# Mamba2 chunk jobs: prefetched double-buffered decay tiles, reordered ScalarE and GpSimd work, and new PSUM placement for the inter-chunk output

A Trainium2 kernel in Tile, reviewed for correctness before it was run.

## The reference

~~~python
import math
import jax, jax.numpy as jnp
from jax import lax
import numpy as np
D_MODEL = 1024
BATCH = 1
SEQ = 256
DEPTH = 2
HEAD_DIM = 64
BLOCK = 128
RMS_EPS = 1e-6
SWA_Q_HEADS = 8
SWA_KV_HEADS = 2
SWA_WINDOW = 128
FOX_HEADS = 8
SSM_EXPAND = 2
SSM_D_INNER = SSM_EXPAND * D_MODEL
SSM_HEAD_DIM = 64
SSM_HEADS = SSM_D_INNER // SSM_HEAD_DIM
SSM_GROUPS = 4
SSM_STATE = 128
SSM_CONV = 4
SSM_CHUNK = 128
D_FF = 2816
N_ATTN_LAYERS = (DEPTH + 1) // 2
N_SSM_LAYERS = DEPTH // 2
SWA_Q_W = SWA_Q_HEADS * HEAD_DIM
SWA_KV_W = SWA_KV_HEADS * HEAD_DIM
FOX_W = FOX_HEADS * HEAD_DIM
ATTN_SPLITS = np.cumsum([SWA_Q_W, SWA_KV_W, SWA_KV_W, FOX_W, FOX_W, FOX_W]).tolist()
ATTN_IN_W = SWA_Q_W + 2 * SWA_KV_W + 3 * FOX_W + FOX_HEADS
ATTN_OUT_W = SWA_Q_W + FOX_W
SSM_BC_W = SSM_GROUPS * SSM_STATE
SSM_CONV_W = SSM_D_INNER + 2 * SSM_BC_W
SSM_IN_W = SSM_D_INNER + SSM_CONV_W + SSM_HEADS
kernel_name = "hybrid_swa_fox_mamba2_macaron"
def rmsnorm(x, g):
    xf = x.astype(jnp.float32)
    y = xf * lax.rsqrt(jnp.mean(xf * xf, axis=-1, keepdims=True) + RMS_EPS)
    return (y * g.astype(jnp.float32)).astype(x.dtype)
def swiglu(x, w_gate, w_up, w_down):
    return (jax.nn.silu(x @ w_gate) * (x @ w_up)) @ w_down
def sliding_window_sink_attention(q, k, v, sinks):
    b, s, hq, d = q.shape
    nb = s // BLOCK
    g = hq // SWA_KV_HEADS
    f32 = jnp.float32
    qb = q.astype(f32).reshape(b, nb, BLOCK, SWA_KV_HEADS, g, d)
    def with_prev(t):
        tb = t.astype(f32).reshape(b, nb, BLOCK, SWA_KV_HEADS, d)
        prev = jnp.pad(tb, ((0, 0), (1, 0), (0, 0), (0, 0), (0, 0)))[:, :-1]
        return jnp.concatenate([prev, tb], axis=2)
    kc, vc = with_prev(k), with_prev(v)
    scores = jnp.einsum('bnqkgd,bnskd->bnkgqs', qb, kc) * (d ** -0.5)
    qpos = jnp.arange(BLOCK)[:, None] + BLOCK
    kpos = jnp.arange(2 * BLOCK)[None, :]
    rel = qpos - kpos
    in_window = (rel >= 0) & (rel < SWA_WINDOW)
    blk = jnp.arange(nb)[:, None, None]
    valid_key = (blk * BLOCK + kpos[None] - BLOCK) >= 0
    mask = in_window[None] & valid_key
    scores = jnp.where(mask[None, :, None, None], scores, -jnp.inf)
    sink = sinks.astype(f32).reshape(1, 1, SWA_KV_HEADS, g, 1, 1)
    m = jnp.maximum(jnp.max(scores, axis=-1, keepdims=True), sink)
    p = jnp.exp(scores - m)
    denom = jnp.sum(p, axis=-1, keepdims=True) + jnp.exp(sink - m)
    o = jnp.einsum('bnkgqs,bnskd->bnkgqd', p, vc) / denom
    o = o.transpose(0, 1, 4, 2, 3, 5).reshape(b, s, hq * d)
    return o.astype(q.dtype)
def forgetting_attention(q, k, v, log_f):
    b, s, h, d = q.shape
    nb = s // BLOCK
    f32 = jnp.float32
    cum_f = jnp.cumsum(log_f, axis=1)
    kh = k.astype(f32).transpose(0, 2, 1, 3)
    vh = v.astype(f32).transpose(0, 2, 1, 3)
    f_k = cum_f.transpose(0, 2, 1)
    qb = q.astype(f32).reshape(b, nb, BLOCK, h, d).transpose(1, 0, 3, 2, 4)
    f_q = cum_f.reshape(b, nb, BLOCK, h).transpose(1, 0, 3, 2)
    kpos = jnp.arange(s)
    scale = d ** -0.5
    def one_block(args):
        qi, fqi, i = args
        sc = jnp.einsum('bhqd,bhsd->bhqs', qi, kh) * scale + fqi[..., None] - f_k[:, :, None, :]
        qpos = i * BLOCK + jnp.arange(BLOCK)
        sc = jnp.where(kpos[None, :] <= qpos[:, None], sc, -jnp.inf)
        p = jax.nn.softmax(sc, axis=-1)
        return jnp.einsum('bhqs,bhsd->bhqd', p, vh)
    o = lax.map(one_block, (qb, f_q, jnp.arange(nb)))
    return o.transpose(1, 0, 3, 2, 4).reshape(b, s, h * d).astype(q.dtype)
def attention_mixer(u, w_in, forget_bias, swa_q_norm, swa_k_norm, swa_sinks,
                    fox_q_norm, fox_k_norm, w_out):
    b, s, _ = u.shape
    proj = u @ w_in
    qa, ka, va, qf, kf, vf, fl = jnp.split(proj, ATTN_SPLITS, axis=-1)
    qa = rmsnorm(qa.reshape(b, s, SWA_Q_HEADS, HEAD_DIM), swa_q_norm)
    ka = rmsnorm(ka.reshape(b, s, SWA_KV_HEADS, HEAD_DIM), swa_k_norm)
    va = va.reshape(b, s, SWA_KV_HEADS, HEAD_DIM)
    o_a = sliding_window_sink_attention(qa, ka, va, swa_sinks)
    qf = rmsnorm(qf.reshape(b, s, FOX_HEADS, HEAD_DIM), fox_q_norm)
    kf = rmsnorm(kf.reshape(b, s, FOX_HEADS, HEAD_DIM), fox_k_norm)
    vf = vf.reshape(b, s, FOX_HEADS, HEAD_DIM)
    log_f = jax.nn.log_sigmoid(fl.astype(jnp.float32) + forget_bias.astype(jnp.float32))
    o_b = forgetting_attention(qf, kf, vf, log_f)
    return jnp.concatenate([o_a, o_b], axis=-1) @ w_out
def causal_depthwise_conv(x, w, bias):
    k, c = w.shape
    out = lax.conv_general_dilated(
        x, w[:, None, :].astype(x.dtype), window_strides=(1,), padding=((k - 1, 0),),
        dimension_numbers=('NWC', 'WIO', 'NWC'), feature_group_count=c)
    return out + bias
def ssd_chunked(xs, dt, a, b_in, c_in):
    bsz, s, h, p = xs.shape
    g, n = b_in.shape[2], b_in.shape[3]
    r = h // g
    nc, l = s // SSM_CHUNK, SSM_CHUNK
    f32 = jnp.float32
    xd = (xs.astype(f32) * dt[..., None]).reshape(bsz, nc, l, g, r, p)
    ad = (dt * a).reshape(bsz, nc, l, g, r).transpose(0, 3, 4, 1, 2)
    bc = b_in.astype(f32).reshape(bsz, nc, l, g, n)
    cc = c_in.astype(f32).reshape(bsz, nc, l, g, n)
    a_cs = jnp.cumsum(ad, axis=-1)
    causal = jnp.tril(jnp.ones((l, l), dtype=bool))
    seg = a_cs[..., :, None] - a_cs[..., None, :]
    decay_in = jnp.exp(jnp.where(causal, seg, -jnp.inf))
    cb = jnp.einsum('bclgn,bcsgn->bgcls', cc, bc)
    y_diag = jnp.einsum('bgrcls,bcsgrp->bclgrp', cb[:, :, None] * decay_in, xd)
    decay_to_end = jnp.exp(a_cs[..., -1:] - a_cs).transpose(0, 3, 4, 1, 2)
    states = jnp.einsum('bclgn,bclgrp->cbgrpn', bc, xd * decay_to_end[..., None])
    chunk_decay = jnp.exp(a_cs[..., -1]).transpose(3, 0, 1, 2)
    def step(hstate, inp):
        st, dec = inp
        return hstate * dec[..., None, None] + st, hstate
    h0 = jnp.zeros((bsz, g, r, p, n), f32)
    _, h_prev = lax.scan(step, h0, (states, chunk_decay))
    decay_from_start = jnp.exp(a_cs).transpose(0, 3, 4, 1, 2)
    y_off = jnp.einsum('bclgn,cbgrpn->bclgrp', cc, h_prev) * decay_from_start[..., None]
    return (y_diag + y_off).reshape(bsz, s, h, p)
def mamba2_mixer(u, w_in, conv_w, conv_b, dt_bias, a_log, d_skip, norm_g, w_out):
    b, s, _ = u.shape
    f32 = jnp.float32
    proj = u @ w_in
    z, xbc, dt = jnp.split(proj, [SSM_D_INNER, SSM_D_INNER + SSM_CONV_W], axis=-1)
    xbc = jax.nn.silu(causal_depthwise_conv(xbc, conv_w, conv_b))
    xs, b_in, c_in = jnp.split(xbc, [SSM_D_INNER, SSM_D_INNER + SSM_BC_W], axis=-1)
    dt = jax.nn.softplus(dt.astype(f32) + dt_bias.astype(f32))
    a = -jnp.exp(a_log.astype(f32))
    xs = xs.reshape(b, s, SSM_HEADS, SSM_HEAD_DIM)
    y = ssd_chunked(xs, dt, a,
                    b_in.reshape(b, s, SSM_GROUPS, SSM_STATE),
                    c_in.reshape(b, s, SSM_GROUPS, SSM_STATE))
    y = y + d_skip.astype(f32)[:, None] * xs.astype(f32)
    y = y.reshape(b, s, SSM_D_INNER) * jax.nn.silu(z.astype(f32))
    yg = y.reshape(b, s, SSM_GROUPS, SSM_D_INNER // SSM_GROUPS)
    yg = yg * lax.rsqrt(jnp.mean(yg * yg, axis=-1, keepdims=True) + RMS_EPS)
    y = yg.reshape(b, s, SSM_D_INNER) * norm_g.astype(f32)
    return y.astype(u.dtype) @ w_out
def setup_inputs(seed: int = 0) -> dict:
    key = jax.random.key(seed)
    ks = iter(jax.random.split(key, 40))
    f32 = jnp.float32
    def nrm(shape, scale):
        return jax.random.normal(next(ks), shape, f32) * scale
    def gain(shape):
        return 1.0 + nrm(shape, 0.02)
    def uni(shape, lo, hi):
        return jax.random.uniform(next(ks), shape, f32, minval=lo, maxval=hi)
    L, NA, NS = DEPTH, N_ATTN_LAYERS, N_SSM_LAYERS
    dt0 = jnp.exp(uni((NS, SSM_HEADS), math.log(1e-3), math.log(1e-1)))
    return {
        "x": nrm((BATCH, SEQ, D_MODEL), 1.0),
        "ffn1_norm": gain((L, D_MODEL)),
        "ffn1_w_gate": nrm((L, D_MODEL, D_FF), D_MODEL ** -0.5),
        "ffn1_w_up": nrm((L, D_MODEL, D_FF), D_MODEL ** -0.5),
        "ffn1_w_down": nrm((L, D_FF, D_MODEL), D_FF ** -0.5),
        "mix_norm": gain((L, D_MODEL)),
        "ffn2_norm": gain((L, D_MODEL)),
        "ffn2_w_gate": nrm((L, D_MODEL, D_FF), D_MODEL ** -0.5),
        "ffn2_w_up": nrm((L, D_MODEL, D_FF), D_MODEL ** -0.5),
        "ffn2_w_down": nrm((L, D_FF, D_MODEL), D_FF ** -0.5),
        "attn_w_in": nrm((NA, D_MODEL, ATTN_IN_W), D_MODEL ** -0.5),
        "attn_forget_bias": uni((NA, FOX_HEADS), 2.0, 5.0),
        "swa_q_norm": gain((NA, HEAD_DIM)),
        "swa_k_norm": gain((NA, HEAD_DIM)),
        "swa_sinks": nrm((NA, SWA_Q_HEADS), 0.5),
        "fox_q_norm": gain((NA, HEAD_DIM)),
        "fox_k_norm": gain((NA, HEAD_DIM)),
        "attn_w_out": nrm((NA, ATTN_OUT_W, D_MODEL), ATTN_OUT_W ** -0.5),
        "ssm_w_in": nrm((NS, D_MODEL, SSM_IN_W), D_MODEL ** -0.5),
        "ssm_conv_w": nrm((NS, SSM_CONV, SSM_CONV_W), SSM_CONV ** -0.5),
        "ssm_conv_b": nrm((NS, SSM_CONV_W), 0.02),
        "ssm_dt_bias": dt0 + jnp.log(-jnp.expm1(-dt0)),
        "ssm_a_log": jnp.log(uni((NS, SSM_HEADS), 1.0, 16.0)),
        "ssm_d_skip": gain((NS, SSM_HEADS)),
        "ssm_norm": gain((NS, SSM_D_INNER)),
        "ssm_w_out": nrm((NS, SSM_D_INNER, D_MODEL), SSM_D_INNER ** -0.5),
    }
def reference(x, ffn1_norm, ffn1_w_gate, ffn1_w_up, ffn1_w_down, mix_norm,
              ffn2_norm, ffn2_w_gate, ffn2_w_up, ffn2_w_down,
              attn_w_in, attn_forget_bias, swa_q_norm, swa_k_norm, swa_sinks,
              fox_q_norm, fox_k_norm, attn_w_out,
              ssm_w_in, ssm_conv_w, ssm_conv_b, ssm_dt_bias, ssm_a_log,
              ssm_d_skip, ssm_norm, ssm_w_out):
    h = x
    for layer in range(DEPTH):
        h = h + 0.5 * swiglu(rmsnorm(h, ffn1_norm[layer]),
                             ffn1_w_gate[layer], ffn1_w_up[layer], ffn1_w_down[layer])
        u = rmsnorm(h, mix_norm[layer])
        i = layer // 2
        if layer % 2 == 0:
            h = h + attention_mixer(u, attn_w_in[i], attn_forget_bias[i],
                                    swa_q_norm[i], swa_k_norm[i], swa_sinks[i],
                                    fox_q_norm[i], fox_k_norm[i], attn_w_out[i])
        else:
            h = h + mamba2_mixer(u, ssm_w_in[i], ssm_conv_w[i], ssm_conv_b[i],
                                 ssm_dt_bias[i], ssm_a_log[i], ssm_d_skip[i],
                                 ssm_norm[i], ssm_w_out[i])
        h = h + 0.5 * swiglu(rmsnorm(h, ffn2_norm[layer]),
                             ffn2_w_gate[layer], ffn2_w_up[layer], ffn2_w_down[layer])
    return h
_first_inputs = setup_inputs
def setup_inputs(seed=0):
    import zlib
    import numpy as np
    out = dict(_first_inputs(seed))
    spreads = {}
    factors = {'ffn1_norm': 3.668,
     'ffn2_norm': 4.887,
     'swa_q_norm': 8.0,
     'swa_k_norm': 8.0,
     'swa_sinks': 8.0,
     'fox_q_norm': 8.0,
     'fox_k_norm': 8.0,
     'ssm_conv_b': 2.892,
     'ssm_d_skip': 7.844,
     'ssm_norm': 4.393}
    for name, (base, spread) in spreads.items():
        noise = np.random.default_rng([zlib.crc32(name.encode()), seed]).standard_normal(out[name].shape)
        drawn = base * np.exp(spread * noise) if base else spread * noise
        out[name] = __import__('jax').numpy.asarray(drawn.astype(out[name].dtype))
    for name, factor in factors.items():
        out[name] = (out[name] * factor).astype(out[name].dtype)
    return out
_narrow_inputs = setup_inputs
def setup_inputs(seed=0):
    out = dict(_narrow_inputs(seed))
    wider = {'swa_sinks': 12.0, 'ssm_a_log': 3.34, 'ssm_d_skip': 10.14, 'ssm_norm': 7.4}
    for name, times in wider.items():
        mean = out[name].mean()
        out[name] = (mean + times * (out[name] - mean)).astype(out[name].dtype)
    return out
_drawn_inputs = setup_inputs
def setup_inputs(seed=0):
    import zlib
    import numpy as np
    out = dict(_drawn_inputs(seed))
    spreads = {}
    factors = {'swa_sinks': 5.628}
    for name, (base, spread) in spreads.items():
        noise = np.random.default_rng([zlib.crc32(name.encode()), seed]).standard_normal(out[name].shape)
        drawn = base * np.exp(spread * noise) if base else spread * noise
        out[name] = __import__('jax').numpy.asarray(drawn.astype(out[name].dtype))
    for name, factor in factors.items():
        out[name] = (out[name] * factor).astype(out[name].dtype)
    return out
~~~

## The kernel before

This version passed the check below.

Parts that the change does not touch are left out, as marked.

~~~python
from contextlib import ExitStack, nullcontext
import concourse.bass as bass
import concourse.tile as tile
from concourse import mybir
from concourse.masks import make_identity
from concourse._compat import with_exitstack
F32 = mybir.dt.float32
F32R = mybir.dt.float32r
AF = mybir.ActivationFunctionType
ALU = mybir.AluOpType
AX = mybir.AxisListType
P = 128
S = 256
D = 1024
KT = D // P
DFF = 2816
NFT = DFF // P
HD = 64
EPS = 1e-6
BIG = 1.0e30
NB = 8
RAW = 4
PF = 4
TAIL = 4
L_N0, L_N1, L_NX = 6.5, 3.0, 16.5
HIGH = 300
WARM = 6
CONV = 0
L_HEAD, L_FG, L_SM, L_PT = 7.0, 20.0, 5.0, 2.5
L_DT, L_GATE, L_S0, L_S1, L_S2, L_S3, L_SD = 18.0, 7.0, 2.0, 6.0, 1.0, 2.0, 6.0
WIN = 3
C_FL = 0
C_DT = C_FL + KT * 32
C_CW = C_DT + KT * 32
C_CB = C_CW + 24 * 4
C_QA = C_CB + 24
C_KA = C_QA + 1
C_QF = C_KA + 1
C_KF = C_QF + 1
C_FB = C_KF + 1
C_DB = C_FB + 1
C_AL = C_DB + 1
NSM = C_AL + 1
HK = NFT - 2
DOWN = [(c, k) for k0, k1 in ((0, HK), (HK, NFT)) for c in range(2) for k in range(k0, k1)]
START = [(b, k) for k in range(KT - 2) for b in range(4)]
START += [(b, k) for b in range(4) for k in range(KT - 2, KT)]
DOWN += [(c, k) for c in range(2, KT) for k in range(NFT)]
class Weights:
    def __init__(self, nc, raw, hl, src):
        self.nc, self.raw, self.hl, self.src = nc, raw, hl, src
        self.n = src.shape[0]
        self.loaded = self.split = self.next = self.freed = 0
        self.raws, self.parts = {}, {}
    def load(self, upto):
        while self.loaded < min(upto, self.n):
            t = self.raw.tile([P, 1024], F32, tag="raw", name="raw")
            if self.loaded:
                self.nc.sync.dma_start(t, self.src[self.loaded])
            self.raws[self.loaded] = t
            self.loaded += 1
    def convert(self):
        u = self.split
        self.load(u + RAW)
        w = self.raws.pop(u)
        hi = self.hl.tile([P, 1024], F32R, tag="hi", name="hi")
        lo = self.hl.tile([P, 1024], F32R, tag="lo", name="lo")
        self.split += 1
        self.parts[u] = (hi, lo)
        n = 1024 if u > 1 else 512 if u else 256
        for c in range(0, 1024, n):
            if c == 512:
                yield
            cs = slice(c, c + n)
            self.nc.scalar.copy(hi[:, cs], w[:, cs])
            self.nc.vector.tensor_tensor(lo[:, cs], w[:, cs], hi[:, cs].bitcast(F32), ALU.subtract)
        yield
    def ahead(self, upto):
        upto = min(upto, self.freed + NB, self.n)
# ... lines 80 to 82 left out
    def take(self):
# ... lines 84 to 86 left out
        assert u < self.split
        return self.parts.pop(u)
    def free(self, n=1):
        self.freed += n
@with_exitstack
def tile_trunk(ctx, tc, x, wp, sm, gains, ssm_norm, sinks, dskip, out):
    nc = tc.nc
    V, A, G, T = nc.vector, nc.scalar, nc.gpsimd, nc.tensor
    cp = ctx.enter_context(tc.tile_pool(name="cp", bufs=1))
    raw = ctx.enter_context(tc.tile_pool(name="rawp", bufs=RAW))
    hl = ctx.enter_context(tc.tile_pool(name="hlp", bufs=NB))
    st = ctx.enter_context(tc.tile_pool(name="stp", bufs=4))
    ps = ctx.enter_context(tc.tile_pool(name="psp", bufs=4, space=bass.MemoryType.PSUM))
    pt = ctx.enter_context(tc.tile_pool(name="ptp", bufs=2, space=bass.MemoryType.PSUM))
    pb_ = ctx.enter_context(tc.tile_pool(name="pbp", bufs=2, space=bass.MemoryType.PSUM))
    dr = ctx.enter_context(tc.tile_pool(name="drp", bufs=1, space=bass.MemoryType.DRAM))
    def bank():
        return ps.tile([P, 512], F32, tag="mm", name="mm")
    def sbank():
        return pb_.tile([P, 512], F32, tag="sb", name="sb")
    def tbank():
        return pt.tile([P, 512], F32, tag="tp", name="tp")
    h = cp.tile([P, KT, S], F32, name="h")
    gn = cp.tile([P, 6 * KT], F32, name="gn")
    smt = cp.tile([P, NSM], F32, name="smt")
    W = Weights(nc, raw, hl, wp)
    nc.scalar.dma_start(gn, gains)
    W.load(1)
    for c0, c1 in ((0, 256), (256, 1024)):
        nc.sync.dma_start(W.raws[0][:, c0:c1], wp[0, :, c0:c1])
    for k0, k1 in ((0, 1), (1, 2), (2, 4), (4, 6), (6, 8)):
        nc.scalar.dma_start(h[:, k0:k1, :], x[:, k0:k1, :])
    W.load(RAW)
    idle = cp.tile([P, P], F32, name="idle")
# ... lines 121 to 124 left out
    ident = cp.tile([P, P], F32, name="ident")
    make_identity(nc, ident)
    mhalf = cp.tile([P, 8], F32, name="mhalf")
    V.memset(mhalf, -0.5)
    one2 = cp.tile([P, 2], F32, name="one2")
    V.memset(one2, 1.0)
    A.activation(one2, one2, AF.Copy)
    xhl = cp.tile([P, KT, 2, S], F32R, name="xhl")
# ... lines 133 to 135 left out
    def step(g):
        try:
            due[g] = now[0] + (next(g) or 0.0)
        except StopIteration:
            if g in bg:
# ... lines 141 to 158 left out
    def split_evac(dh, dl, src):
        i = A.copy(dh, src)
        V.tensor_tensor(dl, src, dh.bitcast(F32), ALU.subtract)
        return i
    def rstd_of(ssq, n, add=None):
        r = st.tile([P, n], F32, tag="rstd", name="rstd")
        if add is None:
            G.tensor_scalar(r, ssq, EPS, None, ALU.add)
        else:
            G.tensor_scalar(r, ssq, add, EPS, ALU.add, ALU.add)
        G.tensor_tensor(r, r, mhalf[:, 0:n], ALU.pow)
        return r
    sqa = cp.tile([P, S], F32, name="sqa")
    rn = {}
    def refresh(k, norm, sq=True):
        g = gn[:, norm * KT + k : norm * KT + k + 1]
        i = A.activation(xh[:, k, :], h[:, k, :], AF.Copy, scale=g)
        V.scalar_tensor_tensor(xl[:, k, :], h[:, k, :], g, xh[:, k, :].bitcast(F32),
                               ALU.mult, ALU.subtract)
        if sq:
            squares(k)
        return i
    def squares(k):
        q = cp.tile([P, S], F32, tag="sq", name="sqb", bufs=3) if k else sqa
        A.activation(q, h[:, k, :], AF.Square, scale=1.0 / 32.0)
        if k:
            G.tensor_tensor(sqa, sqa, q, ALU.add)
    def norm_job(high=HIGH):
# ... lines 187 to 192 left out
        with tc.high_priority(offset=high) if high else nullcontext():
            r = st.tile([P, 2], F32, tag="rn", name="rn")
            V.tensor_scalar(r, b[:, 0:4:2], EPS, None, ALU.add)
            G.tensor_tensor(r, r, mhalf[:, 0:2], ALU.pow)
        yield L_N1
        b = tbank()
        for t in range(2):
            T.matmul(b[:, t * P : (t + 1) * P], r[:, t : t + 1].broadcast_to([P, P]), ident,
                     start=True, stop=True)
        with tc.high_priority(offset=high) if high else nullcontext():
            rB = cp.tile([P, S], F32, tag="rB", name="rB", bufs=2)
            A.copy(rB, b[:, 0:S])
        rn[0], rn[1] = r, rB
        yield
    def post_norm(delay=L_N0, high=HIGH):
        j = norm_job(high)
        post(j, delay=delay)
        return j
    def rb2():
        return rn[1][:, None, :].broadcast_to([P, 2, S])
    def pairs(acc):
        return acc.rearrange("p (k c) -> p k c", k=2)
    def mm_a(acc, sh, sl_, wh, wl, start, stop):
        T.matmul(acc, sh, wh, start=start, stop=False)
# ... lines 217 to 222 left out
    def chunk(nk=2, nu=4):
        accs = [bank(), bank()]
        n = 1024 // nk
        for j in range(nu):
# ... lines 227 to 235 left out
            W.free()
        return accs
    def pair_t(first=False):
        acc = bank()
        us = [None, None]
        runs = [(0, 0, 6), (1, 0, 6), (0, 6, 8), (1, 6, 8)] if first else [(0, 0, 8), (1, 0, 8)]
        for q, k0, k1 in runs:
            if us[q] is None:
# ... lines 244 to 251 left out
            if k1 == KT:
                W.free()
        return acc
    def proj_out(order, hi_of, lo_of, norm, before=None):
        accs = [bank() for _ in range(4)]
        n = len(order)
        def mm(u, i, b):
# ... lines 259 to 275 left out
        for b in range(4):
            for q, i in enumerate(range(n - TAIL, n)):
                mm(us[q], i, b)
                if b == 3:
                    W.free()
            with tc.high_priority(offset=HIGH):
                hv = h[:, 2 * b : 2 * b + 2, :].rearrange("p k c -> p (k c)")
                V.tensor_tensor(hv, accs[b], hv, ALU.add)
                refresh(2 * b, norm)
                refresh(2 * b + 1, norm)
        return post_norm()
    def run(u, blocks):
        def cut(j):
            return slice(j * P, (j + 1) * P)
        for acc, j, m, first, _ in blocks:
            T.matmul(acc, u[0][:, cut(j)], m.rearrange("p e c -> p (e c)"), start=first, stop=False)
# ... lines 292 to 298 left out
    def ffn(nj, norm, ready=3):
        with tc.tile_pool(name="ffp", bufs=1, reuse_waits="tile") as fp:
            ht = fp.tile([P, NFT, 2, S], F32R, name="ht")
            def total(acc, tag):
                b_ = fp.tile([P, S], F32, tag="lo" + tag, name="lo" + tag, bufs=2)
                A.copy(b_, acc[:, S : 2 * S])
                t_ = fp.tile([P, S], F32, tag="sum" + tag, name="sum" + tag, bufs=4)
                V.tensor_tensor(t_, acc[:, 0:S], b_, ALU.add)
                return t_
            def gate(s_):
                V.tensor_tensor(s_, s_, rn[1], ALU.mult)
                A.activation(s_, s_, AF.Silu)
                V.tensor_tensor(s_, s_, rn[1], ALU.mult)
            def up(f, t_, s_):
                V.tensor_tensor(t_, t_, s_, ALU.mult)
                split_evac(ht[:, f, 0, :], ht[:, f, 1, :], t_)
            accs = [sbank(), sbank(), bank(), bank()]
# ... lines 316 to 352 left out
            for n, (d, k) in enumerate(DOWN):
# ... lines 354 to 363 left out
                if k == NFT - 1:
                    with tc.high_priority(offset=HIGH):
                        for e in range(2):
                            V.scalar_tensor_tensor(h[:, d, :], accs[d][:, e * S : (e + 1) * S], 0.5,
                                                   h[:, d, :], ALU.mult, ALU.add)
                        if norm is None:
                            nc.sync.dma_start(out[:, d, :], h[:, d, :])
                        else:
                            refresh(d, norm)
            return None if norm is None else post_norm()
    def split_small(pool, c0, n, tag, bufs):
        a = pool.tile([P, 2, n], F32R, tag=tag, name="wsm", bufs=bufs)
        A.copy(a[:, 0, :], smt[:, c0 : c0 + n])
        V.tensor_tensor(a[:, 1, :], smt[:, c0 : c0 + n], a[:, 0, :].bitcast(F32), ALU.subtract)
        return a[:, 0, :], a[:, 1, :]
    def small_proj(w2):
        acc = bank()
        o = acc[0:32, 0:S]
        wh, wl = w2
        for k in range(KT):
# ... lines 384 to 386 left out
            T.matmul(o, wl[:, ksl], xh[:, k, :], start=False, stop=(k == KT - 1))
        return o
    def log1p_exp(q, xb):
        l, e, u = q
        A.activation(e, xb, AF.Abs)
        i = A.activation(e, e, AF.Exp, scale=-1.0)
        V.tensor_scalar(u, e, 1.0, None, ALU.add)
        A.activation(l, u, AF.Ln)
        V.scalar_tensor_tensor(e, u, 1.0, e, ALU.subtract, ALU.subtract)
        V.reciprocal(u, u)
        V.tensor_tensor(e, e, u, ALU.mult)
        V.tensor_tensor(l, l, e, ALU.subtract)
        return i
    def attention(nj, norm):
        with ExitStack() as es:
            ap = es.enter_context(tc.tile_pool(name="atp", bufs=1, reuse_waits="tile"))
            kfT = ap.tile([P, 4, S], F32, name="kfT")
            qfT = ap.tile([P, 4, S], F32, name="qfT")
            qaT = ap.tile([P, 4, S], F32, name="qaT")
            kaT = ap.tile([P, 2, S], F32, name="kaT")
            vf = ap.tile([P, 2, 512], F32, name="vf")
            va = ap.tile([P, 2, P], F32, name="va")
            oh = ap.tile([P, 8, S], F32R, name="oh")
            ol = ap.tile([P, 8, S], F32R, name="ol")
            fbc = ap.tile([P, 8, S], F32, name="fbc")
            nb0 = ap.tile([P, 8, P], F32, name="nb0")
            fq = ap.tile([P, 2, 32], F32, name="fq")
            snk = ap.tile([P, 8], F32, name="snk")
            msk = ap.tile([P, 2, P], F32, name="msk")
            wfl = split_small(ap, C_FL, KT * 32, "wfl", 1)
            nc.sync.dma_start(snk, sinks.partition_broadcast(P))
            V.memset(msk, 0.0)
            G.affine_select(out=msk[:, 0, :], in_=msk[:, 0, :], pattern=[[1, P]],
                            compare_op=ALU.is_ge, fill=BIG, base=-1, channel_multiplier=-1)
            G.affine_select(out=msk[:, 1, :], in_=msk[:, 1, :], pattern=[[-1, P]],
                            compare_op=ALU.is_ge, fill=BIG, base=0, channel_multiplier=1)
            def head_norm(acc, nh, dst, gcol, t, dup=1):
                w = nh * HD
                sq = ap.tile([P, 512], F32, tag="sq", name="sq", bufs=2)
                A.activation(sq[:, 0:w], acc[:, 0:w], AF.Square, scale=rs8[:, t : t + 1])
                ssq = st.tile([P, 8], F32, tag="hss", name="hss")
                V.tensor_reduce(ssq[:, 0:nh], sq[:, 0:w].rearrange("p (n d) -> p n d", n=nh),
                                AX.X, ALU.add)
                r = rstd_of(ssq[:, 0:nh], nh)
                G.tensor_scalar(r, r, rn[0][:, t : t + 1], None, ALU.mult)
                av = acc[:, 0:w].rearrange("p (n d) -> p n d", n=nh)
                hv = ap.tile([P, 512], F32, tag="hv", name="hv", bufs=2)
                for q in range(dup):
                    o_ = hv[:, 0 : w * dup].rearrange("p (n q d) -> p n q d", n=nh, q=dup)[:, :, q, :]
                    V.tensor_tensor(o_, av, r[:, :, None].broadcast_to([P, nh, HD]), ALU.mult)
                yield L_HEAD
                b = tbank()
                nt = w * dup // P
                for k in range(nt):
                    T.transpose(b[:, k * P : (k + 1) * P], hv[:, k * P : (k + 1) * P], ident)
                A.activation(dst[:, 0:nt, t * P : (t + 1) * P],
                             b[:, 0 : nt * P].rearrange("p (k c) -> p k c", k=nt),
                             AF.Copy, scale=smt[:, gcol : gcol + 1])
                yield
            def forget(acc):
                q = ap.tile([32, 4, S], F32, name="fq4")
                xb, l, lf, one = (q[:, i, :] for i in range(4))
                V.tensor_tensor(xb, acc, rn[1][0:32, :], ALU.mult)
                V.tensor_scalar(xb, xb, smt[0:32, C_FB : C_FB + 1], None, ALU.add)
                log1p_exp((l, lf, one), xb)
                V.scalar_tensor_tensor(lf, xb, 0.0, l, ALU.min, ALU.subtract)
                G.memset(one, 1.0)
                cum = xb
                V.tensor_tensor_scan(cum, one, lf, 0.0, ALU.mult, ALU.add)
                scr = dr.tile([8, S], F32, name="scr_f")
                nc.sync.dma_start(scr, cum[0:8, :])
                nc.sync.dma_start(fbc, scr[None, :, :].partition_broadcast(P))
                yield L_FG
                b = tbank()
                for t in range(2):
                    T.transpose(b[:, t * 32 : (t + 1) * 32], cum[:, t * P : (t + 1) * P],
                                ident[0:32, 0:32])
                V.tensor_copy(fq, b[:, 0:64].rearrange("p (t c) -> p t c", t=2))
                yield
                for dst, src in ((nb0, fbc[:, :, 0:P]), (fbc[:, :, P:S], fbc[:, :, P:S])):
                    G.affine_select(out=dst, in_=src, pattern=[[0, 8], [-1, P]],
                                    compare_op=ALU.is_ge, fill=BIG, base=0, channel_multiplier=1)
                yield
            def attend(fox, t, pairs):
                K = P * (t + 1)
                npr = len(pairs)
                qT = qfT if fox else qaT
                sc = [sbank(), sbank()]
                for q, j in enumerate(pairs):
                    for e in range(2):
                        rs = slice(e * HD, e * HD + HD)
                        kT_ = kfT[rs, j, 0:K] if fox else kaT[rs, j // 2, 0:K]
                        T.matmul(sc[e][:, q * K : (q + 1) * K], qT[rs, j, t * P : (t + 1) * P],
                                 kT_, start=True, stop=True)
                nh = 2 * npr
                pb = ap.tile([P, 2, 512], F32, tag="pb", name="pb", bufs=2)
                mx = st.tile([P, 2, 4], F32, tag="mx", name="mx")
                den = st.tile([P, 2, 4], F32, tag="den", name="den")
                for e in range(2):
                    sv = sc[e][:, 0 : npr * K].rearrange("p (n k) -> p n k", n=npr)
                    pv = pb[:, e, 0 : npr * K].rearrange("p (n k) -> p n k", n=npr)
                    if fox:
                        h0 = 2 * pairs[0] + e
                        nb = (fbc if t else nb0)[:, h0 : h0 + 2 * npr - 1 : 2, :]
                    else:
                        nb = msk.rearrange("p a b -> p (a b)")[:, None, S - K : S].broadcast_to([P, npr, K])
                    V.scalar_tensor_tensor(pv, sv, 0.125, nb, ALU.mult, ALU.subtract)
                for e in range(2):
                    pv = pb[:, e, 0 : npr * K].rearrange("p (n k) -> p n k", n=npr)
# ... lines 496 to 500 left out
                nm = st.tile([P, 2, 4], F32, tag="nm", name="nm")
                if fox:
# ... lines 503 to 505 left out
                    V.tensor_tensor(nm[:, :, 0:npr], fv, mx[:, :, 0:npr], ALU.subtract)
                else:
                    V.tensor_scalar(nm[:, :, 0:npr], mx[:, :, 0:npr], -1.0, None, ALU.mult)
                for e in range(2):
                    for q in range(npr):
                        pq = pb[:, e, q * K : (q + 1) * K]
                        A.activation(pq, pq, AF.Exp, bias=nm[:, e, q : q + 1],
                                     accum_out=den[:, e, q : q + 1])
                if not fox:
                    es_ = st.tile([P, 2, 4], F32, tag="es", name="es")
# ... lines 516 to 518 left out
                rd = st.tile([P, 2, 4], F32, tag="rd", name="rd")
                V.reciprocal(rd[:, :, 0:npr], den[:, :, 0:npr])
                pv = pb[:, :, 0 : npr * K].rearrange("p e (n k) -> p e n k", n=npr)
                V.tensor_tensor(pv, pv, rd[:, :, 0:npr, None].broadcast_to([P, 2, npr, K]), ALU.mult)
                yield L_SM
                pT = ap.tile([P, 2, 512], F32, tag="pT", name="pT", bufs=2)
                for e in range(2):
# ... lines 526 to 528 left out
                    if e:
                        A.copy(pT[:, e, 0 : npr * K], b[:, 0 : npr * K])
                    else:
                        V.tensor_copy(pT[:, e, 0 : npr * K], b[:, 0 : npr * K])
                yield L_PT
                o = sbank()
                nk = K // P
                for q, j in enumerate(pairs):
                    for k in range(nk):
                        for e in range(2):
                            if fox:
                                c = (2 * j + e) * HD
                                v_ = vf[:, k, c : c + HD]
                            else:
                                v_ = va[:, k, (j // 2) * HD : (j // 2 + 1) * HD]
                            T.matmul(o[e * HD : (e + 1) * HD, q * P : (q + 1) * P], v_,
                                     pT[:, e, (q * nk + k) * P : (q * nk + k + 1) * P],
                                     start=(k == 0), stop=(k == nk - 1))
                kt0 = (4 if fox else 0) + pairs[0]
                split_evac(oh[:, kt0 : kt0 + npr, t * P : (t + 1) * P],
                           ol[:, kt0 : kt0 + npr, t * P : (t + 1) * P],
                           o[:, 0 : npr * P].rearrange("p (k c) -> p k c", k=npr))
                yield
            aqa = chunk()
            need(nj)
            rs8 = st.tile([P, 2], F32, tag="rs8", name="rs8")
            G.tensor_scalar(rs8, rn[0], 0.125, None, ALU.mult)
            qa_j = [head_norm(aqa[t], 8, qaT, C_QA, t) for t in range(2)]
            post(*qa_j)
# ... lines 558 to 561 left out
            for t in range(2):
                A.activation(va[:, t, :], aka[t][:, P : 2 * P], AF.Copy, scale=rn[0][:, t : t + 1])
            ka_j = [head_norm(aka[t], 2, kaT, C_KA, t, dup=2) for t in range(2)]
            post(*ka_j)
# ... lines 566 to 579 left out
            for t in range(2):
                A.activation(vf[:, t, :], avf[t], AF.Copy, scale=rn[0][:, t : t + 1])
            fd = qf_j + kf_j + [fg_j]
            fox = [attend(True, 0, [0, 1, 2, 3]), attend(True, 1, [0, 1]),
# ... lines 584 to 586 left out
            def before(i):
                if i >= 4:
                    need(*fox)
            return proj_out(list(range(8)), lambda k: oh[:, k, :], lambda k: ol[:, k, :],
                            norm, before)
    def ssm(nj, norm):
        with ExitStack() as es:
            sp = es.enter_context(tc.tile_pool(name="ssp", bufs=1, reuse_waits="tile"))
            CT = sp.tile([P, 4, S], F32, name="CT")
            BT = sp.tile([P, 4, S], F32, name="BT")
            yhl = {}
            db = sp.tile([P, 32], F32, name="db")
            dtn = sp.tile([P, 2, 32], F32, name="dtn")
            acn = sp.tile([P, 2, 32], F32, name="acn")
            nac = sp.tile([P, 2, 32], F32, name="nac")
            eac = sp.tile([P, 32], F32, name="eac")
            scr = dr.tile([32, S], F32, name="scr_a")
            wdt = split_small(sp, C_DT, KT * 32, "yb", 8)
            nc.sync.dma_start(db, dskip.partition_broadcast(P))
            def dts(acc):
                q = sp.tile([32, 4, S], F32, tag="yb", name="dq4", bufs=8)
                xb, l, ad, one = (q[:, i, :] for i in range(4))
                V.tensor_tensor(xb, acc, rn[1][0:32, :], ALU.mult)
                V.tensor_scalar(xb, xb, smt[0:32, C_DB : C_DB + 1], None, ALU.add)
                first = log1p_exp((l, ad, one), xb)
                V.scalar_tensor_tensor(xb, xb, 0.0, l, ALU.max, ALU.add)
                dT, ac = xb, l
                ea = sp.tile([32, 1], F32, name="ea")
                with tc.issue_after(first.ins):
                    A.activation(ea, smt[0:32, C_AL : C_AL + 1], AF.Exp)
                V.tensor_scalar(ad, dT, ea, -1.0, ALU.mult, ALU.mult)
                G.memset(one, 1.0)
                for c in range(2):
                    cs = slice(c * P, (c + 1) * P)
                    V.tensor_tensor_scan(ac[:, cs], one[:, cs], ad[:, cs], 0.0, ALU.mult, ALU.add)
                nc.sync.dma_start(scr, ac)
                yield L_DT
                b = tbank()
                i32 = ident[0:32, 0:32]
                for t in range(2):
                    T.transpose(b[:, t * 32 : (t + 1) * 32], dT[:, t * P : (t + 1) * P], i32)
                    T.transpose(b[:, 64 + t * 32 : 96 + t * 32], ac[:, t * P : (t + 1) * P], i32)
                V.tensor_copy(dtn, b[:, 0:64].rearrange("p (t c) -> p t c", t=2))
                V.tensor_copy(acn, b[:, 64:128].rearrange("p (t c) -> p t c", t=2))
                V.tensor_scalar(nac, acn, -1.0, None, ALU.mult)
                yield
            def conv2(acc, cts, dsts):
                xr = sp.tile([P, 512], F32, tag="cvx", name="cvx", bufs=2)
                V.tensor_tensor(pairs(xr), pairs(acc), rb2(), ALU.mult)
                for q in range(2):
                    ct, dst = cts[q], dsts[q]
                    a_ = xr[:, q * S : (q + 1) * S]
                    o_ = sp.tile([P, S], F32, tag="cv", name="cv", bufs=2)
                    cw = smt[:, C_CW + ct * 4 : C_CW + ct * 4 + 4]
                    A.activation(o_, a_, AF.Identity, scale=cw[:, 3:4],
                                 bias=smt[:, C_CB + ct : C_CB + ct + 1])
                    for d_ in range(1, 4):
                        V.scalar_tensor_tensor(o_[:, d_:S], a_[:, 0 : S - d_], cw[:, 3 - d_ : 4 - d_],
                                               o_[:, d_:S], ALU.mult, ALU.add)
                    A.activation(dst, o_, AF.Silu)
            y1, ngs = {}, {}
            def ssd(g, xT):
                hs = slice(g * 8, g * 8 + 8)
                sg = sp.tile([P, 2, 8, P], F32, tag="seg", name="seg", bufs=1)
                for c in range(2):
                    nc.sync.dma_start(sg[:, c], scr[None, hs, c * P : (c + 1) * P].partition_broadcast(P))
                for c in range(2):
                    G.affine_select(out=sg[:, c], in_=sg[:, c], pattern=[[0, 8], [1, P]],
                                    compare_op=ALU.is_ge, fill=-BIG, base=0, channel_multiplier=-1)
                b = tbank()
                for c in range(2):
                    cs = slice(c * P, (c + 1) * P)
                    T.matmul(b[:, cs], BT[:, g, cs], CT[:, g, cs], start=True, stop=True)
                T.transpose(b[:, 256:384], BT[:, g, 0:P], ident)
                cb = sp.tile([P, 2, P], F32, tag="cb", name="cb", bufs=2)
                A.copy(cb, b[:, 0:S].rearrange("p (c l) -> p c l", c=2))
                bn = sp.tile([P, P], F32, tag="bn", name="bn", bufs=2)
                A.copy(bn, b[:, 256:384])
                yield L_S0
                yt = sp.tile([P, 2, 8, HD], F32, tag="yb", name="y1", bufs=8)
                xd = []
                for c in range(2):
                    b = tbank()
                    for k in range(4):
                        T.transpose(b[:, k * P : (k + 1) * P], xT[:, k, c * P : (c + 1) * P], ident)
                    bv = b.rearrange("p (n d) -> p n d", n=8)
                    A.copy(yt[:, c], bv)
                    xd_ = sp.tile([P, 8, HD], F32, tag="xd", name="xd", bufs=2)
                    V.tensor_tensor(xd_, bv, dtn[:, c, hs, None].broadcast_to([P, 8, HD]), ALU.mult)
                    G.tensor_tensor(yt[:, c], yt[:, c], db[:, hs, None].broadcast_to([P, 8, HD]), ALU.mult)
                    xd.append(xd_)
                    yield
                i = None
                for c in (1, 0):
                    for q in range(8):
                        with tc.issue_after(i.ins) if i is not None else nullcontext():
                            i = A.activation(sg[:, c, q, :], sg[:, c, q, :], AF.Exp,
                                             bias=nac[:, c, g * 8 + q : g * 8 + q + 1])
                if g == 0:
                    with tc.issue_after(i.ins):
                        A.activation(eac, acn[:, 1, :], AF.Exp)
                xe = sp.tile([P, 8, HD], F32, tag="xe", name="xe", bufs=2)
                V.tensor_tensor(xe, xd[0], sg[:, 0, :, P - 1 : P].broadcast_to([P, 8, HD]), ALU.mult)
                for c in range(2):
                    V.tensor_tensor(sg[:, c], sg[:, c], cb[:, c : c + 1, :].broadcast_to([P, 8, P]), ALU.mult)
                    yield L_S1 + L_S2 * c
                bs = sbank()
                T.matmul(bs, bn, xe.rearrange("p n d -> p (n d)"), start=True, stop=True)
                sta = sp.tile([P, 512], F32, tag="sta", name="sta", bufs=1)
                A.copy(sta, bs)
                yield L_S3
                for c in range(2):
                    b = sbank()
                    for q in range(8):
                        for e in range(2):
                            es_ = slice(e * 64, e * 64 + 64)
                            T.matmul(b[es_, q * HD : (q + 1) * HD], sg[:, c, q, es_], xd[c][:, q, :],
                                     start=True, stop=True)
                    V.tensor_tensor(yt[:, c], yt[:, c], b.rearrange("p (n d) -> p n d", n=8), ALU.add)
                    yield
                b = sbank()
                T.matmul(b, CT[:, g, P:S], sta, start=True, stop=True)
                tmp = sp.tile([P, 8, HD], F32, tag="xe", name="tmp", bufs=2)
                V.tensor_tensor(tmp, b.rearrange("p (n d) -> p n d", n=8),
                                eac[:, hs, None].broadcast_to([P, 8, HD]), ALU.mult)
                V.tensor_tensor(yt[:, 1], yt[:, 1], tmp, ALU.add)
                y1[g] = yt
                yield
            def gate(g, t, sz):
                if t == 0:
                    yhl[g] = (sp.tile([P, 4, S], F32R, tag="yb", name="yh", bufs=8),
                              sp.tile([P, 4, S], F32R, tag="yb", name="yl", bufs=8))
                    ngs[g] = sp.tile([P, 512], F32, tag="ng", name="ng", bufs=1)
                    nc.sync.dma_start(ngs[g], ssm_norm[:, g * 512 : (g + 1) * 512].partition_broadcast(P))
                yh, yl = yhl[g]
                y = y1[g][:, t].rearrange("p n d -> p (n d)")
                V.tensor_tensor(y, y, sz, ALU.mult)
                ssq = st.tile([P, 1], F32, tag="gss", name="gss")
                A.activation(sz, y, AF.Square, scale=512.0 ** -0.5, accum_out=ssq)
                r = rstd_of(ssq, 1)
                V.scalar_tensor_tensor(sz, y, r, ngs[g], ALU.mult, ALU.mult)
                yield L_GATE
                b = tbank()
                for k in range(4):
                    T.transpose(b[:, k * P : (k + 1) * P], sz[:, k * P : (k + 1) * P], ident)
                ts_ = slice(t * P, (t + 1) * P)
                split_evac(yh[:, :, ts_], yl[:, :, ts_],
                           b.rearrange("p (k c) -> p k c", k=4))
                yield
            def silu_z(accs):
                r = []
                for t in range(2):
                    s_ = sp.tile([P, 512], F32, tag="sz", name="sz", bufs=4)
                    A.activation(s_, accs[t], AF.Silu, scale=rn[0][:, t : t + 1])
                    r.append(s_)
                return r
            jobs, gates = [], []
            def pair(cts, dsts):
                conv2(pair_t(), cts, dsts)
            for g in range(4):
                if g > 1:
                    need(jobs[g - 2])
                xT = sp.tile([P, 4, S], F32, tag="xsT", name="xsT", bufs=2)
                bc = (16 + g, 20 + g), (BT[:, g, :], CT[:, g, :])
                if g == 0:
                    a0 = pair_t(True)
                    aj = small_proj(wdt)
                    tick(2.6)
                    a1 = pair_t()
                    need(nj)
                    conv2(a0, *bc)
                    jd = dts(aj)
                    post(jd)
                    conv2(a1, (0, 1), (xT[:, 0, :], xT[:, 1, :]))
                else:
                    pair(*bc)
                for q in range(2 if g == 0 else 0, 4, 2):
                    pair((g * 4 + q, g * 4 + q + 1), (xT[:, q, :], xT[:, q + 1, :]))
                jobs.append(ssd(g, xT))
                post(jobs[g], delay=L_SD, after=[jd] + jobs[:g])
                az = chunk()
                if g > 1:
                    need(*gates[g - 2])
                sz = silu_z(az)
                gates.append([gate(g, t, sz[t]) for t in range(2)])
                post(*gates[g], after=[jobs[g]])
            def before(i):
                if i % 4 == 0:
                    need(*gates[i // 4])
            return proj_out(list(range(16)), lambda k: yhl[k // 4][0][:, k % 4, :],
                            lambda k: yhl[k // 4][1][:, k % 4, :], norm, before)
    for k in range(KT):
# ... lines 779 to 782 left out
    W.ahead(RAW + 1)
    with tc.issue_after(last.ins):
        for k in range(KT):
            squares(k)
# ... lines 787 to 794 left out
def _pack(i):
# ... lines 796 to 849 left out
    gains = np.stack([i["ffn1_norm"][0], i["mix_norm"][0], i["ffn2_norm"][0],
                      i["ffn1_norm"][1], i["mix_norm"][1], i["ffn2_norm"][1]])
    return {
        "x": np.ascontiguousarray(i["x"][0].T.reshape(KT, P, S).transpose(1, 0, 2)),
        "wp": wp,
# ... lines 855 to 860 left out
def kernel(**inputs):
# ... lines 862 to 869 left out
    for name, a in packed.items():
        arrays[f"in_{name}_dram"] = a
        args.append(nc.dram_tensor(f"in_{name}_dram", a.shape, _mybir.dt.from_np(a.dtype), kind="ExternalInput").ap())
    args.append(nc.dram_tensor("out_0_dram", (P, KT, S), _mybir.dt.float32, kind="ExternalOutput").ap())
    with _tile.TileContext(nc) as tc:
        tile_trunk(tc, *args)
    r = _run(nc, [arrays], core_ids=[0])
    o = r.results[0]["out_0_dram"]
    return _np.ascontiguousarray(o.transpose(2, 1, 0)).reshape(1, S, D)
~~~

## The change

The change takes waits out of the background `ssd` jobs. The decay tile `seg` gets two buffers, so group g+1's broadcast DMA is issued while group g is still being worked on, and `cb` and `bn` drop to one buffer to pay for it. `issue_after` edges keep the next group's mask behind the skip product and its exponentials behind the previous gate's squares, and the gate yields while its reciprocal root is computed. The inter-chunk output moves from the two-bank `sb` tag to the `mm` tag, so it no longer queues behind the diagonal products.

~~~diff
--- before.py
+++ after.py
@@ -26,9 +26,9 @@
 HIGH = 300
 WARM = 6
 CONV = 0
 L_HEAD, L_FG, L_SM, L_PT = 7.0, 20.0, 5.0, 2.5
-L_DT, L_GATE, L_S0, L_S1, L_S2, L_S3, L_SD = 18.0, 7.0, 2.0, 6.0, 1.0, 2.0, 6.0
+L_DT, L_GATE, L_S0, L_S1, L_S2, L_S3, L_SD, L_RT = 18.0, 7.0, 2.0, 6.0, 1.0, 2.0, 6.0, 2.0
 WIN = 3
 C_FL = 0
 C_DT = C_FL + KT * 32
 C_CW = C_DT + KT * 32
@@ -644,26 +644,34 @@
                         V.scalar_tensor_tensor(o_[:, d_:S], a_[:, 0 : S - d_], cw[:, 3 - d_ : 4 - d_],
                                                o_[:, d_:S], ALU.mult, ALU.add)
                     A.activation(dst, o_, AF.Silu)
             y1, ngs = {}, {}
+            sgs, skip, squared = {}, {}, {}
+            def seg(g):
+                sg = sgs[g] = sp.tile([P, 2, 8, P], F32, tag="seg", name="seg", bufs=2)
+                for c in range(2):
+                    nc.sync.dma_start(sg[:, c], scr[None, g * 8 : g * 8 + 8, c * P : (c + 1) * P]
+                                      .partition_broadcast(P))
+                return sg
             def ssd(g, xT):
                 hs = slice(g * 8, g * 8 + 8)
-                sg = sp.tile([P, 2, 8, P], F32, tag="seg", name="seg", bufs=1)
+                sg = seg(g) if g == 0 else sgs[g]
                 for c in range(2):
-                    nc.sync.dma_start(sg[:, c], scr[None, hs, c * P : (c + 1) * P].partition_broadcast(P))
-                for c in range(2):
-                    G.affine_select(out=sg[:, c], in_=sg[:, c], pattern=[[0, 8], [1, P]],
-                                    compare_op=ALU.is_ge, fill=-BIG, base=0, channel_multiplier=-1)
+                    with tc.issue_after(skip[g - 1].ins) if g else nullcontext():
+                        G.affine_select(out=sg[:, c], in_=sg[:, c], pattern=[[0, 8], [1, P]],
+                                        compare_op=ALU.is_ge, fill=-BIG, base=0, channel_multiplier=-1)
                 b = tbank()
                 for c in range(2):
                     cs = slice(c * P, (c + 1) * P)
                     T.matmul(b[:, cs], BT[:, g, cs], CT[:, g, cs], start=True, stop=True)
                 T.transpose(b[:, 256:384], BT[:, g, 0:P], ident)
-                cb = sp.tile([P, 2, P], F32, tag="cb", name="cb", bufs=2)
+                cb = sp.tile([P, 2, P], F32, tag="cb", name="cb", bufs=1)
                 A.copy(cb, b[:, 0:S].rearrange("p (c l) -> p c l", c=2))
-                bn = sp.tile([P, P], F32, tag="bn", name="bn", bufs=2)
+                bn = sp.tile([P, P], F32, tag="bn", name="bn", bufs=1)
                 A.copy(bn, b[:, 256:384])
                 yield L_S0
+                if g < 3:
+                    seg(g + 1)
                 yt = sp.tile([P, 2, 8, HD], F32, tag="yb", name="y1", bufs=8)
                 xd = []
                 for c in range(2):
                     b = tbank()
@@ -672,12 +680,13 @@
                     bv = b.rearrange("p (n d) -> p n d", n=8)
                     A.copy(yt[:, c], bv)
                     xd_ = sp.tile([P, 8, HD], F32, tag="xd", name="xd", bufs=2)
                     V.tensor_tensor(xd_, bv, dtn[:, c, hs, None].broadcast_to([P, 8, HD]), ALU.mult)
-                    G.tensor_tensor(yt[:, c], yt[:, c], db[:, hs, None].broadcast_to([P, 8, HD]), ALU.mult)
+                    skip[g] = G.tensor_tensor(yt[:, c], yt[:, c], db[:, hs, None].broadcast_to([P, 8, HD]),
+                                              ALU.mult)
                     xd.append(xd_)
                     yield
-                i = None
+                i = squared.get((g - 1, 1)) or squared.get((g - 1, 0))
                 for c in (1, 0):
                     for q in range(8):
                         with tc.issue_after(i.ins) if i is not None else nullcontext():
                             i = A.activation(sg[:, c, q, :], sg[:, c, q, :], AF.Exp,
@@ -703,9 +712,9 @@
                             T.matmul(b[es_, q * HD : (q + 1) * HD], sg[:, c, q, es_], xd[c][:, q, :],
                                      start=True, stop=True)
                     V.tensor_tensor(yt[:, c], yt[:, c], b.rearrange("p (n d) -> p n d", n=8), ALU.add)
                     yield
-                b = sbank()
+                b = bank()
                 T.matmul(b, CT[:, g, P:S], sta, start=True, stop=True)
                 tmp = sp.tile([P, 8, HD], F32, tag="xe", name="tmp", bufs=2)
                 V.tensor_tensor(tmp, b.rearrange("p (n d) -> p n d", n=8),
                                 eac[:, hs, None].broadcast_to([P, 8, HD]), ALU.mult)
@@ -721,12 +730,13 @@
                 yh, yl = yhl[g]
                 y = y1[g][:, t].rearrange("p n d -> p (n d)")
                 V.tensor_tensor(y, y, sz, ALU.mult)
                 ssq = st.tile([P, 1], F32, tag="gss", name="gss")
-                A.activation(sz, y, AF.Square, scale=512.0 ** -0.5, accum_out=ssq)
+                squared[g, t] = A.activation(sz, y, AF.Square, scale=512.0 ** -0.5, accum_out=ssq)
                 r = rstd_of(ssq, 1)
+                yield L_RT
                 V.scalar_tensor_tensor(sz, y, r, ngs[g], ALU.mult, ALU.mult)
-                yield L_GATE
+                yield L_GATE - L_RT
                 b = tbank()
                 for k in range(4):
                     T.transpose(b[:, k * P : (k + 1) * P], sz[:, k * P : (k + 1) * P], ident)
                 ts_ = slice(t * P, (t + 1) * P)
~~~

## The check

The check is the build for the chip, then a run in the instruction-level simulator with its race detector on. The run must end, and the outputs must be finite and agree with the reference within bounds. The ways it can end:

A. it passes
B. a data race: two accesses to the same memory (SBUF, PSUM or DRAM) that nothing orders, a PSUM bank conflict among them
C. a semaphore race: a wait that different increments can meet, or an increment or clear that is not ordered with a wait and can change what the wait sees
D. deadlock or hang: instructions wait on each other for ever, whether the build finds the cycle, the simulator stops, or the run times out
E. NaN or inf turns up in an output or on the way
F. wrong values: finite, but they differ from the reference by more than the check allows
G. a read of memory that was never written or still holds another tile's data, or an access out of bounds
H. the build refuses the kernel: no space, an operand or instruction that the hardware rules do not allow, or a check of the builder such as low-precision accumulation
I. the chip stops the program with an error

## The review, before the run

**SBUF space.** `seg` grows from 8 to 16 KiB per partition, while `cb` and `bn` give back 1.5 KiB.
- The visible outer pools come to about 115.0 KiB: `cp` 33.75, `raw` 16, `hl` 64, `st` about 1.25.
- The `ssp` pool comes to about 92.5 KiB, of which `yb` is 32 and `seg` 16.
- The sum is about 207.5 KiB, against the roughly 208 KiB that the Trainium skill's SBUF page leaves on trn2. It fits with a few hundred bytes to spare, unless an omitted line holds another tile.

**`seg` rotation.** `seg(g + 1)` is written inside `ssd(g)` after its first yield. Jobs are serial through `after=[jd] + jobs[:g]`, so `seg(g + 2)` comes only after `ssd(g)` has ended. Two slots suffice. The DMA reads `scr`, which `dts` wrote earlier, and Tile tracks that dependence.

**`cb` and `bn` at one buffer.** Both are written in the first step of `ssd(g)` and last read in that same job, so serial jobs make this safe.

**Ordering edges.** `skip[g - 1]` exists because the earlier job has finished. `squared.get(...)` may be None, and `nullcontext` covers that. Each edge points from a later instruction to an earlier one on the same engine, so the edges alone close no cycle.

**Gate.** The extra yield keeps `r`, `sz` and `ngs[g]` alive longer. `rstd` has four slots. A later `ng` load just waits for the earlier gate's reader, which does not depend on it. The numerics are unchanged.

**PSUM, the least trusted place.** The pools hold 4 `mm` banks, 2 `tp` and 2 `sb`, which uses all eight banks the skill's PSUM page gives. In the visible code, background jobs took only `sbank()` and `tbank()`, leaving the `mm` banks to the foreground. The change makes one step of `ssd` take an `mm` bank: `b = bank()` before `T.matmul(b, CT[:, g, P:S], sta, ...)`.

For groups 0 to 2 this is harmless. It competes with `pair_t` (one bank) and `chunk` (two), whose evacuations do not depend on that job.

Group 3 is different. `jobs[3]` is posted just before `az = chunk()`, and no `need(jobs[3])` stands between there and `proj_out`.
- A weight unit is about 2.6 µs, judging by the size of `tick(2.6)`, so the four units of `chunk` cover about 10.4 µs.
- The job starts after `L_SD` = 6. Before the inter-chunk matmul it still yields 2 + 6 + 7 + 2 = 17 µs.
- The matmul is therefore emitted about 23 µs or more after posting, some five units into `proj_out`.

`proj_out` begins with `accs = [bank() for _ in range(4)]`. All four should be first written at its first weight unit and released only after the tail, at `V.tensor_tensor(hv, accs[b], hv, ALU.add)`. With `TAIL = 4`, the tail consumes units 12 to 15, which read `yhl[3]`.

The cycle is then:
- `jobs[3]`'s bank waits for one of the `accs` to be released.
- That `accs` bank waits for matmuls 12 to 15.
- Those wait for `yh` and `yl` of group 3, at t = 1.
- Those wait for `yt[:, 1] += tmp`.
- `tmp` waits for the matmul into the bank that cannot be had.

Reordering cannot help, because tiles of one tag take slots in the order the code first writes them. With `sbank()` the cycle did not exist, since the visible part of `proj_out` holds no `sb` bank. The remaining doubt is the omitted body of `proj_out` and of the job driver. The `before` callback, which asks for `gates[3]` only at unit 12, indicates that the job is meant to overlap the projection.

**Chances.** A 8, B 1, C 1, D 80, E 1, F 1, G 1, H 6, I 1.

Forecast: D

## The result

The version deadlocked.

~~~text
DeadlockException: Deadlock detected!
Tile mm_9065 (needed by I-9066, InstMatmult from kernel.py::717) is waiting for a slot of tag 'mm' (without tag= or offset=, a tile's tag is its name) of pool 'psp' (bufs=4); all of that tag's slots are held by mm_8714, mm_8715, mm_8716, mm_8717.
Tile hi_9383 (needed by I-9385, InstTensorCopy from kernel.py::75) is waiting for a slot of tag 'hi' (without tag= or offset=, a tile's tag is its name) of pool 'hlp' (bufs=8); all of that tag's slots are held by hi_9055, hi_9106, hi_9138, hi_9168, hi_9212, hi_9218, hi_9224, hi_9230.
Tile raw_9403 (needed by I-9404, InstDMACopy from kernel.py::59) is waiting for a slot of tag 'raw' (without tag= or offset=, a tile's tag is its name) of pool 'rawp' (bufs=4); all of that tag's slots are held by raw_9216, raw_9222, raw_9228, raw_9381.
If the tiles on a line above must be live at the same time, raise bufs= for their tag or give some of them another tag.
  line 884, in kernel: with _tile.TileContext(nc) as tc:
~~~

## The repair

A later version passed the same check. Against the failing version:

~~~diff
--- before.py
+++ after.py
@@ -707,19 +707,19 @@
                 for c in range(2):
                     b = sbank()
                     for q in range(8):
                         for e in range(2):
                             es_ = slice(e * 64, e * 64 + 64)
                             T.matmul(b[es_, q * HD : (q + 1) * HD], sg[:, c, q, es_], xd[c][:, q, :],
                                      start=True, stop=True)
                     V.tensor_tensor(yt[:, c], yt[:, c], b.rearrange("p (n d) -> p n d", n=8), ALU.add)
                     yield
-                b = bank()
+                b = sbank()
                 T.matmul(b, CT[:, g, P:S], sta, start=True, stop=True)
                 tmp = sp.tile([P, 8, HD], F32, tag="xe", name="tmp", bufs=2)
                 V.tensor_tensor(tmp, b.rearrange("p (n d) -> p n d", n=8),
                                 eac[:, hs, None].broadcast_to([P, 8, HD]), ALU.mult)
                 V.tensor_tensor(yt[:, 1], yt[:, 1], tmp, ALU.add)
                 y1[g] = yt
                 yield
             def gate(g, t, sz):
                 if t == 0:
~~~

## Why

**The fault.** The cause is one line of the change: in `ssd`, `b = sbank()` became `b = bank()` before `T.matmul(b, CT[:, g, P:S], sta, start=True, stop=True)`. Counting from the repair's hunk header at 707, that matmul is line 717, the line that the message names for I-9066. The step now takes its bank from tag `mm` of pool `psp`, which has `bufs=4`.

**The holders.** The four slots belong to mm_8714 to mm_8717, four consecutive numbers. Of the visible `bank()` callers, only `accs = [bank() for _ in range(4)]` in `proj_out` makes four in a row. Each is released only after `V.tensor_tensor(hv, accs[b], hv, ALU.add)`, which follows the last `TAIL` units of that bank.

**Code order.**
1. `proj_out` makes its four `mm` tiles, and the first weight units write them.
2. While further units are issued, background steps of `ssd` are interleaved with them. One of these makes mm_9065 and its matmul.
3. After that come the remaining units, then the tail matmuls and the adds that empty the four banks.

The holders come first, the waiter second, and the holders' release third.

**Who waits for whom, if the waiting job is that of group 3.**
- The matmul into mm_9065 waits for one of the four accumulators to be released.
- Each accumulator waits for its tail matmuls, units 12 to 15, which read `yhl[3]`.
- `yhl[3]` is written by `gate(3, t, ...)`, which reads `y1[3]`.
- `y1[3]` includes `V.tensor_tensor(yt[:, 1], yt[:, 1], tmp, ALU.add)`, and `tmp` reads the bank that the matmul cannot get.

The circle is closed. Reordering cannot open it, because every link is a data dependence or a held slot, and tiles of one tag take slots in the order the code first writes them.

**The other two message lines.** They fit as consequences. All eight `hi` slots are held by weight units that have not been consumed, so the conversion at line 75 waits. With conversions stopped, the four `raw` slots stay full and the load at line 59 waits. Raising `bufs` for `hi` or `raw` would not touch the circle (not run). A fifth `mm` bank does not fit beside the others, since the pools already claim 4 + 2 + 2 banks.

**The repair.** It changes that one line back to `sbank()`, and the check passes. This is a cure. Tag `sb` has two slots, the visible part of `proj_out` takes none of them, and the earlier `sb` tiles of the same job are emptied by `A.copy(sta, bs)` and the adds into `yt[:, c]`. Those instructions depend on nothing in the projection.

The rest of the change stays in the passing version: two `seg` buffers with the prefetch, one buffer each for `cb` and `bn`, the `issue_after` edges and the extra `yield L_RT`. None of it had to change for the check to pass.

**Not settled.** The message does not give the group of the waiting job. `need(jobs[g - 2])` forces only `jobs[0]` and `jobs[1]`, so both `jobs[2]` and `jobs[3]` can still be open when `proj_out` starts. Group 2 closes the same circle through units 8 to 11, which read `yhl[2]` and are accumulated into the same banks. The omitted lines of `proj_out` and of the job driver would show which.

## On a chip

As it stands no program reaches the chip, because the circle over slots is found when the kernel is built. A program made with the same waits would hang on a chip too: the Trainium skill's TensorE page says matmuls start and complete in program order, so the tail matmuls behind the blocked one could never free its bank. That is reasoned from the page and the code; nothing was run on a chip.

## The review in hindsight

The forecast was right, and the message confirms the place and the four held slots; the rest of the circle is read from the code. The deciding step was to ask how long each `mm` bank is held: the banks of `pair_t` and `chunk` are emptied without help from the job, while the four of `proj_out` are "released only after the tail". Following the tail back through `yhl[3]`, `yt[:, 1]` and `tmp` then closed the circle.

One statement was too strong: "For groups 0 to 2 this is harmless." It assumed that `jobs[2]` has ended before `proj_out`. The last `need(jobs[g - 2])`, at g = 3, forces only `jobs[1]`, and group 2's gates are first asked for at unit 8 of the projection. So group 2 could have met the same held banks. The letter does not depend on it.

## What to carry to other kernels

When a change moves a tile to another tag, list every holder of the new tag and what must run before each one releases its slot. If all slots of the tag are held when the tile asks for one, and every one of those releases depends, even through several steps, on that tile, the kernel deadlocks, whatever the number of idle slots at other times. Look hardest at background work interleaved with a consumer that holds all slots of a tag until that same work is done. In a deadlock message with several lines, find the line whose wait closes a circle; the others may only be queued behind it.
